# A change to a kernel

A Trainium2 kernel in raw Bass. Each change is traced through the code before it is run; then its result is given, and at the end why.

## The inputs

From the reference program:

~~~python
D_MODEL = 1024
BATCH = 1
SEQ = 256
DEPTH = 2
N_RET_HEADS = 4
RET_HEAD_DIM = 128
RET_WIDTH = N_RET_HEADS * RET_HEAD_DIM
POOL_WINDOWS = (2, 4, 8, 16)
POOL_GROUP_DIM = 128
POOL_WIDTH = len(POOL_WINDOWS) * POOL_GROUP_DIM
MIX_WIDTH = RET_WIDTH + POOL_WIDTH
IN_WIDTH = 4 * RET_WIDTH + POOL_WIDTH
CHUNK = 128
ROPE_BASE = 10000.0
CONV_WIDTH = 31
D_FF = -(-8 * D_MODEL // (3 * 256)) * 256
EPS = 1e-6
N_EVEN = (DEPTH + 1) // 2
N_ODD = DEPTH // 2
N_MIXERS = 2
CONV_WIDTH_2 = 3
HEAD_DIM = 64
N_Q_HEADS = D_MODEL // HEAD_DIM
N_KV_HEADS = 4
GROUP = N_Q_HEADS // N_KV_HEADS
WINDOW = 128
BLOCK = 128
D_FF_2 = ((8 * D_MODEL // 3 + 255) // 256) * 256
QKV_WIDTH = (N_Q_HEADS + 2 * N_KV_HEADS) * HEAD_DIM
N_CONV_LAYERS = (DEPTH + 1) // 2
N_ATTN_LAYERS = DEPTH // 2
_drawn_inputs = setup_inputs
def setup_inputs(seed=0):
    out = dict(first_inputs(seed))
    for name, value in second_inputs(seed + 1).items():
        if name != "x":
            out[name + "_2"] = value
    return out
def setup_inputs(seed=0):
    import zlib
    import numpy as np
    out = dict(_drawn_inputs(seed))
    spreads = {}
    factors = {'conv_b_pw1': 7.315,
     'conv_b_dw': 3.604,
     'conv_ln_b': 7.818,
     'conv_b_pw2': 4.713,
     'attn_q_gain_2': 5.508,
     'attn_k_gain_2': 7.588,
     'attn_sinks_2': 74.83}
    for name, (base, spread) in spreads.items():
        noise = np.random.default_rng([zlib.crc32(name.encode()), seed]).standard_normal(out[name].shape)
        drawn = base * np.exp(spread * noise) if base else spread * noise
        out[name] = __import__('jax').numpy.asarray(drawn.astype(out[name].dtype))
    for name, factor in factors.items():
        out[name] = (out[name] * factor).astype(out[name].dtype)
    return out
~~~

## The kernel

This version passes the check below. Parts that the changes do not touch are left out, as marked.

~~~python
from contextlib import ExitStack
import numpy as np
import concourse.bass as bass
from concourse import mybir
F32 = mybir.dt.float32
F32R = mybir.dt.float32r
I32 = mybir.dt.int32
ALU = mybir.AluOpType
ACT = mybir.ActivationFunctionType
AX = mybir.AxisListType
P = 128
D = 1024
T = 256
KD = D // P
# ... lines 15 to 21 left out
SCR = 12190
# ... lines 23 to 31 left out
for _name, _n in (("mix_g", 16), ("inv", 1), ("sgn", 1), ("ffn_g", 16), ("fin_g", 8), ("ret_g", 4), ("pool_s", 4), ("b_pw1", 16),
                  ("b_dw", 8), ("ln_g", 8), ("ln_b", 8), ("b_pw2", 8), ("w_c3", 24),
# ... lines 34 to 53 left out
G_CI, G_CO, G_F2 = 1472, 1664, 1728
# ... lines 55 to 68 left out
def upto(g):
    assert g in MARKS
    return int(MARKED[g])
# ... lines 72 to 75 left out
def halves(ap):
    return ap.rearrange("p (a b) -> p a b", a=2)
# ... lines 78 to 80 left out
        out[i] = n
        n += c
    return out
PAIRED = (1, 5, 7)
H_AT = tally((i, 4 if i in PAIRED else 8) for i in range(1, 9))
ADD_AT = tally((i, 1 if i == 0 else 14 if i == 4 else 7) for i in range(8))
SQ_AT = tally((i, (0, 8, 8, 8, 16, 8, 8, 8)[i]) for i in range(8))
RBC_AT = tally((i, 0 if i == 6 else 1) for i in range(8))
FFN_OF = {2: 0, 4: 1, 6: 2, 8: 3}
FH_AT = tally((s, KD if s % 2 == 0 else KF) for s in range(8))
RET_ORDER = (4, 5, 6, 7, 0, 1, 2, 3)
LAST_LATE = (0, 1, 2, 3, 4, 5, 6, 8, 9, 10, 11, 12, 13, 14, 7, 15)
def h_done(i, k):
    return H_AT[i] + (k // 2 if i in PAIRED else k) + 1
def x_done(i, k):
    return KD * i + k + 1
def f_done(s, n):
    return FH_AT[s] + n + 1
UP_BANKS = (0, 1, 6, 2)
PAIRS = (0, 6, 4)
# ... lines 101 to 107 stand in the diff
def att_banks():
    order = [("v", 0, 0), ("s", 3, 0), ("s", 3, 1), ("v", 1, 0)]
    for p in range(2, 8):
        order += [("w", p, 0), ("w", p, 1)]
        if p < 6:
            order += [("s", p + 2, 0), ("s", p + 2, 1)]
        order.append(("v", p, 0))
        if p == 3:
            order.append(("t", 3, 0))
    free = (7, 0, 1, 6)
    at = {key: free[n % 4] for n, key in enumerate(order)}
    before = {key: order[n - 4] if n >= 4 else (("s", 2, 0), ("x", 0, 0), ("x", 1, 0), ("w", 1, 0))[n]
              for n, key in enumerate(order)}
    at.update({("s", 0, 0): 7, ("s", 0, 1): 4, ("s", 1, 0): 5, ("s", 1, 1): 3, ("s", 2, 0): 7, ("s", 2, 1): 5,
               ("w", 0, 0): 6, ("w", 0, 1): 2, ("w", 1, 0): 6, ("w", 1, 1): 3,
               ("t", 0, 0): 3, ("t", 1, 0): 7, ("t", 2, 0): 4})
    before.update({("s", 0, 0): ("m", 6, 0), ("s", 0, 1): ("k", 0, 0), ("s", 1, 0): ("k", 1, 0), ("s", 1, 1): ("t", 0, 0),
                   ("s", 2, 0): ("t", 1, 0), ("s", 2, 1): ("s", 1, 0),
                   ("w", 0, 0): ("n", 1, 0), ("w", 0, 1): ("n", 1, 0), ("w", 1, 0): ("w", 0, 0), ("w", 1, 1): ("s", 1, 1),
                   ("t", 0, 0): None, ("t", 1, 0): ("s", 0, 0), ("t", 2, 0): ("s", 0, 1)})
    return at, before
ATT_BANK, ATT_BEFORE = att_banks()
class Own:
    def __init__(self, sem):
        self.sem, self.n = sem, 0
    def mark(self, instruction):
        instruction.then_inc(self.sem, 1)
        self.n += 1
        return self.n
def model_kernel(nc, w, poolw, xT, pos, cols, rows, consts, convs, shifts, out):
    ctx = ExitStack()
    with ctx:
        def sb(name, shape, dt=F32):
            return ctx.enter_context(nc.sbuf_tensor(name, shape, dt))
        def sem(name):
            return ctx.enter_context(nc.semaphore(name))
        raw_t = sb("raw_t", [P, RAW, CHUNK])
        hi_t = sb("hi_t", [P, RING, PIECE], F32R)
        lo_t = sb("lo_t", [P, RING, PIECE], F32R)
        h = sb("h", [P, KD, T])
        x2 = sb("x2", [P, KD, 2, T], F32R)
        f2 = sb("f2", [P, KF, 2, T], F32R)
        xh, xl, fh, fl = x2[:, :, 0, :], x2[:, :, 1, :], f2[:, :, 0, :], f2[:, :, 1, :]
        cst = sb("cst", [P, NCONST])
        col = sb("col", [P, NCOL])
        row = sb("row", [P, NROW])
        cv = sb("cv", [P, NCONV])
        pw = sb("pw", [P, 4, P])
        one = sb("one", [P, P])
        mh = sb("mh", [P, 32])
        rbc = sb("rbc", [P, T])
        rb2 = sb("rb2", [P, T])
        ssum = sb("ssum", [P, T])
        sq = sb("sq", [P, 2, T])
        part = sb("part", [P, 1])
        st = sb("st", [P, 6, 2])
        ssum2 = sb("ssum2", [P, T])
        gg = sb("gg", [P, KD])
        scr = sb("scr", [P, SCR])
        banks = ctx.enter_context(nc.psum_tensor("banks", [P, 8, 512], F32))
# ... lines 168 to 171 left out
        s_hi, s_lo, s_tiles = sem("hi"), sem("lo"), sem("tiles")
# ... lines 173 to 176 left out
        s_spread, s_rbc = sem("spread"), sem("rbc")
        s_fh, s_fl = sem("fh"), sem("fl")
        dv, pl = Own(sem("dve_own")), Own(sem("pool_own"))
        def colv(name, i):
            return col[:, COLS[name] + i:COLS[name] + i + 1]
        def scratch(off, n):
            return scr[:, off:off + n]
        GAIN = {0: ("mix_g", 0), 1: ("ffn_g", 0), 2: ("mix_g", 8), 3: ("ffn_g", 8),
                5: ("ffn2_g", 0), 6: ("mix2_g", 8), 7: ("ffn2_g", 8)}
        def gain(i, k):
            return gg[:, k:k + 1] if i == 4 else colv(GAIN[i][0], GAIN[i][1] + k)
# ... lines 188 to 238 left out
        def early_hi(e, k):
            e.wait_ge(s_first[max(k // 2 + 1, min(k, 1)) if k else 0], 16)
            e.activation(early_half(hi_t, k), early_raw(k), ACT.Copy).then_inc(s_hi if k % 2 else s_hi_half, 1)
        def early_lo(e, k):
            e.wait_ge(s_hi if k % 2 else s_hi_half, k // 2 + 1)
            e.tensor_tensor(early_half(lo_t, k), early_raw(k), early_half(hi_t, k).bitcast(F32),
                            ALU.subtract).then_inc(s_lo if k % 2 else s_lo_half, 1)
        def split_hi(e, p):
            arrived(e, p)
            if p >= RING:
                e.wait_ge(s_tiles, upto(8 * (p - RING) + 7))
            e.activation(hi_t[:, p % RING, :], raw_of(p), ACT.Copy).then_inc(s_hi, 1)
        def split_lo(e, p):
            if p >= RING:
                e.wait_ge(s_tiles, upto(8 * (p - RING) + 7))
            e.wait_ge(s_hi, p + 1)
            e.tensor_tensor(lo_t[:, p % RING, :], raw_of(p), hi_t[:, p % RING, :].bitcast(F32),
                            ALU.subtract).then_inc(s_lo, 1)
        hi_next, lo_next = [RING], [EARLY + 1]
        def hi_to(e, c):
            while hi_next[0] < PIECES and 8 * (hi_next[0] - 4) + 3 <= c:
                split_hi(e, hi_next[0])
                hi_next[0] += 1
        def lo_to(e, c):
            while lo_next[0] < PIECES and 8 * (lo_next[0] - 3) + 3 <= c:
                split_lo(e, lo_next[0])
                lo_next[0] += 1
        def act_xh(e, i, k):
            if i:
                e.wait_ge(s_h, h_done(i, k))
            e.activation(xh[:, k, :], h[:, k, :], ACT.Copy, scale=gain(i, k)).then_inc(s_xh, 1)
        def dve_xl(e, i, k):
            e.wait_ge(s_xh, x_done(i, k))
            e.scalar_tensor_tensor(xl[:, k, :], h[:, k, :], gain(i, k), xh[:, k, :].bitcast(F32), ALU.mult,
                                   ALU.subtract).then_inc(s_xl, 1)
        def act_square(e, i, k):
            two = i == 4
            for n, (dst, by) in enumerate(((ssum, {}), (ssum2, {"scale": colv("fin_g", k)}))[:1 + two]):
# ... lines 277 to 297 left out
        def piece(e, g):
            p, r = divmod(g, 8)
            return p % RING, r
        def tile(e, g, dst, k, parts, first, last, arrives=None):
            slot, r = piece(e, g)
            c = slice(r * P, (r + 1) * P)
            if r == 0:
                e.wait_ge(s_hi, g // 8 + 1)
            if arrives:
                e.wait_ge(*arrives[0])
            e.matmul(dst, hi_t[:, slot, c], parts[:, k, 0, :], start=first, stop=False, skip_group_check=True)
            if arrives:
                e.wait_ge(*arrives[1])
            e.matmul(dst, hi_t[:, slot, c], parts[:, k, 1, :], start=False, stop=False, skip_group_check=True)
            if r == 0:
                e.wait_ge(s_lo, g // 8 + 1)
            m = e.matmul(dst, lo_t[:, slot, c], parts[:, k, 0, :], start=False, stop=last, skip_group_check=True)
            if g in MARKS:
                m.then_inc(s_tiles, 1)
        def broad_run(e, g, to, ks, parts, last_k, arrives=None, order=None, low_to=None, low_first=False):
            n = len(to)
            def high():
                for j in order or range(n):
                    slot, r = piece(e, g + j)
                    if r == 0:
                        e.wait_ge(s_hi, (g + j) // 8 + 1)
                    if arrives and (j == 0 or ks[j] != ks[j - 1]):
                        e.wait_ge(*arrives(ks[j])[0])
                        e.wait_ge(*arrives(ks[j])[1])
                    m = e.matmul(halves(banks[:, to[j], :]), hi_t[:, slot, r * P:(r + 1) * P], parts[:, ks[j], :, :],
                                 start=ks[j] == 0 and not low_first, stop=low_first and ks[j] == last_k, skip_group_check=True)
                    if low_first and g + j in MARKS:
                        m.then_inc(s_tiles, 1)
                if low_to is not None:
                    m.then_inc(s_high_sums, 1)
            def low():
                own = low_to is not None
                for j in range(n):
                    slot, r = piece(e, g + j)
                    if r == 0:
                        e.wait_ge(s_lo, (g + j) // 8 + 1)
                    m = e.matmul(banks[:, low_to if own else to[j], 0:T], lo_t[:, slot, r * P:(r + 1) * P], parts[:, ks[j], 0, :],
                                 start=(own or low_first) and ks[j] == 0, stop=not low_first and ks[j] == last_k,
                                 skip_group_check=True)
                    if not low_first and g + j in MARKS:
                        m.then_inc(s_tiles, 1)
            if low_first:
                low()
                high()
            else:
                high()
                low()
        def strip(e, g, dsts, k, first, last, arrives=None):
# ... lines 351 to 365 left out
            if g + 3 in MARKS:
                m.then_inc(s_tiles, 1)
        def x_of(i, k):
            return (s_xh, x_done(i, k)), (s_xl, x_done(i, k))
        def f_of(s, n):
            return (s_fh, f_done(s, n)), (s_fl, f_done(s, n))
# ... lines 372 to 375 left out
        def pe_col_sums(e, i):
            ps = banks[:, rms_bank(i), :]
            e.wait_ge(s_ssum, squares_in(i))
            if i == 0:
                e.wait_ge(s_cst, 16)
            for n, sums in enumerate((ssum, ssum2)[:2 if i == 4 else 1]):
                for a in range(2):
                    c = 2 * n + a
                    m = e.transpose(ps[:, c * P:(c + 1) * P], sums[:, a * P:(a + 1) * P], ident)
            m.then_inc(s_col_sums, 1)
        def dve_mean(e, i):
            e.wait_ge(s_col_sums, i + 1)
            ps = banks[:, rms_bank(i), :]
            n = dv.mark(e.tensor_reduce(st[:, 0, :], by_half(ps[:, 0:T]), AX.X, ALU.add))
            if i == 4:
                n = dv.mark(e.tensor_reduce(st[:, 2, :], by_half(ps[:, T:2 * T]), AX.X, ALU.add))
# ... lines 392 to 403 left out
        def pe_spread(e, i):
            ps = banks[:, rms_bank(i), :]
            e.wait_ge(s_pow, i + 1)
            if i == 0:
                e.wait_ge(s_cst, 16)
            if i == 4:
                spread_tokens(e, ps[:, 0:T], 3)
                spread_tokens(e, ps[:, T:2 * T], 1).then_inc(s_spread, 1)
            else:
                spread_tokens(e, ps[:, 0:T], 1).then_inc(s_spread, 1)
        def dve_rbc(e, i):
            e.wait_ge(s_spread, RBC_AT[i] + 1)
            e.tensor_copy(rbc[:, :], banks[:, rms_bank(i), 0:T]).then_inc(s_rbc, 1)
            e.wait_ge(s_rbc, RBC_AT[i] + 1)
        s_high_sums = sem("high_sums")
        s_side, s_up, s_scaled, s_silu, s_gated = sem("side"), sem("up"), sem("scaled"), sem("silu"), sem("gated")
        t_ring = [scratch(n * 512, 512) for n in range(3)]
        s_ring = [scratch(1536 + n * T, T) for n in range(2)]
        m_ring = [scratch(2048 + n * T, T) for n in range(2)]
        b_ring = [scratch(2560 + n * 512, 512) for n in range(2)]
        def pair_of(u, half):
            return banks[:, PAIRS[u % 3]:PAIRS[u % 3] + 2, half * T:(half + 1) * T]
        def pe_ffn(e, f):
            i, g0, s = 2 * f + 1, G_FFN[f], 2 * f + 1
            both = [PAIRS[v] + t for v in range(WIDE) for t in range(2)]
            for first, n in ((0, 2), (2, 2), (4, 2), (6, 1), (7, 1)):
                broad_run(e, g0 + 4 * first, both * n, [k for k in range(first, first + n) for _ in both], x2, KD - 1,
                          lambda k: x_of(i, k))
            for u in range(WIDE, KF):
                if u >= len(PAIRS):
                    e.wait_ge(s_up, KF * f + u - len(PAIRS) + 1)
                if u == 2:
                    pe_col_sums(e, i)
                broad_run(e, g0 + 16 * u, [PAIRS[u % 3]] * KD + [PAIRS[u % 3] + 1] * KD, [*range(KD), *range(KD)], x2, KD - 1,
                          low_first=u % 2 == 0)
                if u == 2:
                    pe_spread(e, i)
            for n in range(KD):
                if n >= 3:
                    e.wait_ge(s_h, h_done(i + 1, n - 3))
                for first, last in ((0, 16), (16, KF)) if n == 0 else ((0, KF),):
                    broad_run(e, g0 + UP_TILES + KF * n + first, [DOWN_BANKS[n % 3]] * (last - first), range(first, last), f2,
                              KF - 1, (lambda k: f_of(s, k)) if n == 0 else None, None, LOW_BANK if n == KD - 1 else None, n % 2 == 1 and n < KD - 1)
        def dve_ffn(e, f):
# ... lines 448 to 453 left out
            def low(u):
                e.wait_ge(s_fh, f_done(s, u))
                e.tensor_tensor(fl[:, u, :], m_ring[u % 2], fh[:, u, :].bitcast(F32), ALU.subtract).then_inc(s_fl, 1)
            def add(u):
                e.wait_ge(s_side, KF * f + u + 1)
                e.tensor_tensor(halves(t_ring[u % 3]), pair_of(u, 0), halves(b_ring[u % 2]), ALU.add).then_inc(s_up, 1)
# ... lines 460 to 465 left out
            for u in range(KF):
# ... lines 467 to 470 left out
                both = halves(t_ring[u % 3])
                e.wait_ge(s_up, KF * f + u + 1)
                e.tensor_tensor(both, both, stretch(rbc[:, :], 1, 2), ALU.mult).then_inc(s_scaled, 1)
# ... lines 474 to 488 left out
            for n in range(KD):
# ... lines 490 to 493 left out
                else:
                    e.wait_ge(s_tiles, upto(c - 1))
                ps = banks[:, DOWN_BANKS[n % 3], :]
                m = dv.mark(e.tensor_tensor(h[:, n, :], ps[:, 0:T], h[:, n, :], ALU.add))
                e.wait_ge(dv.sem, m)
                m = e.tensor_tensor(h[:, n, :], ps[:, T:2 * T], h[:, n, :], ALU.add)
                if n == KD - 1:
                    m = dv.mark(m)
                    lo_to(e, c)
                    e.wait_ge(dv.sem, m)
                    e.wait_ge(s_tiles, upto(c - 1))
# ... lines 505 to 513 left out
        def act_ffn(e, f):
            i, g0, s = 2 * f + 1, G_FFN[f], 2 * f + 1
            def high(u):
                e.wait_ge(s_gated, KF * f + u + 1)
                e.activation(fh[:, u, :], m_ring[u % 2], ACT.Copy).then_inc(s_fh, 1)
            def side(u):
                e.wait_ge(s_tiles, upto(g0 + 16 * max(u, 1) + 15))
                if u >= 2:
                    e.wait_ge(s_up, KF * f + u - 1)
                e.activation(halves(b_ring[u % 2]), pair_of(u, 1), ACT.Copy).then_inc(s_side, 1)
            hi_to(e, g0 + 32)
            side(0)
            side(1)
            for u in range(KF):
                c = g0 + max(16 * (u + 1), 48)
                hi_to(e, c)
                if u >= WIDE:
                    side(u)
                if u < KF - 1:
                    hi_to(e, c + 3)
# ... lines 534 to 537 left out
                if u:
# ... lines 539 to 541 left out
                    hi_to(e, c + (11 if u > 1 else 3))
            hi_to(e, g0 + UP_TILES + 19)
            for n in range(KD):
                c = g0 + UP_TILES + KF * (n + 1)
                hi_to(e, c)
                if i + 1 < 8:
                    act_xh(e, i + 1, n)
                    if n < KD - 1:
                        hi_to(e, c + 10)
# ... lines 551 to 566 left out
        def dve_out(e, s, g0, n_outer, bias=None):
# ... lines 568 to 572 left out
            for pair in range(4):
                c = g0 + 8 * n_outer + (8 - n_outer) * (2 * pair + 2)
                lo_to(e, c)
                e.wait_ge(s_tiles, upto(c - 1))
                ps = banks[:, OUT_BANKS[pair], :]
                if bias is None:
                    both = h[:, 2 * pair:2 * pair + 2, :]
                    e.tensor_tensor(both, halves(ps), both, ALU.add).then_inc(s_h, 1)
                else:
                    for j in (2 * pair, 2 * pair + 1):
                        e.scalar_tensor_tensor(h[:, j, :], ps[:, (j % 2) * T:(j % 2 + 1) * T], colv(bias, j), h[:, j, :],
# ... lines 584 to 587 left out
        def act_out(e, s, g0, n_outer):
            i = s + 1
            for pair in range(4):
                c = g0 + 8 * n_outer + (8 - n_outer) * (2 * pair + 2)
                hi_to(e, c)
# ... lines 593 to 597 left out
        in_sq = scratch(6 * T, 8 * T).rearrange("p (a b) -> p a b", a=8)
# ... lines 599 to 602 left out
        def act_start(e):
            e.dma_start(col[:, 0:FIRST_COLS], cols[:, 0:FIRST_COLS]).then_inc(s_col0, 16)
            e.wait_ge(s_one, 1)
            e.activation(st[:, 5, 0:1], one[:, 0:1], ACT.Copy)
# ... lines 607 to 613 left out
            for half in range(2):
                e.activation(in_sq[:, 4 * half:4 * half + 4, :], h[:, 4 * half:4 * half + 4, :], ACT.Square).then_inc(s_in_sq, 1)
                split_hi(e, EARLY + half)
            e.wait_ge(s_col, 16)
            e.wait_ge(s_gg, 1)
        def dve_start(e):
# ... lines 620 to 625 left out
            n = dv.mark(e.tensor_copy(w0, posi))
            e.wait_ge(s_col0, 16)
            e.wait_ge(dv.sem, n)
            n = dv.mark(e.tensor_scalar(w1, w0, colv("inv", 0), None, ALU.mult))
            e.wait_ge(dv.sem, n)
            n = dv.mark(e.tensor_scalar(kk, w1, float(1 / TWO_PI), MAGIC, ALU.mult, ALU.add))
            e.wait_ge(dv.sem, n)
            n = dv.mark(e.tensor_scalar(kk, kk, MAGIC, None, ALU.subtract))
            e.wait_ge(s_col, 16)
            e.tensor_tensor(gg[:, :], col[:, COLS["fin_g"]:COLS["fin_g"] + KD],
# ... lines 636 to 638 left out
            q = dv.mark(e.tensor_tensor(in_sq[:, 0:4, :], in_sq[:, 0:4, :], in_sq[:, 4:8, :], ALU.add))
            e.wait_ge(dv.sem, q)
            q = dv.mark(e.tensor_tensor(in_sq[:, 0:2, :], in_sq[:, 0:2, :], in_sq[:, 2:4, :], ALU.add))
            e.wait_ge(dv.sem, q)
            e.tensor_tensor(ssum[:, :], in_sq[:, 0, :], in_sq[:, 1, :], ALU.add).then_inc(s_ssum, 1)
            for c in (P1, P2):
                e.wait_ge(dv.sem, n)
                n = dv.mark(e.scalar_tensor_tensor(w1, kk, -c, w1, ALU.mult, ALU.add))
            lo_to(e, 35)
            dve_mean(e, 0)
            for c in (P3, P4):
                e.wait_ge(dv.sem, n)
                n = dv.mark(e.scalar_tensor_tensor(w1, kk, -c, w1, ALU.mult, ALU.add))
# ... lines 652 to 685 left out
        def pe_first_tiles(e, k):
            half, at = k % 2, k // 2 + 1
            dsts = [banks[:, v, t * T:(t + 1) * T] for v in range(2) for t in range(2)]
            cols_of = [slice((4 * half + j) * P, (4 * half + j + 1) * P) for j in range(4)]
            e.wait_ge(s_hi if half else s_hi_half, at)
# ... lines 691 to 698 left out
            e.wait_ge(s_lo if half else s_lo_half, at)
# ... lines 700 to 702 left out
            if half:
                m.then_inc(s_tiles, 1)
        def pe_retention(e):
            for k in range(KD):
                pe_first_tiles(e, k)
            for u in range(2, 4):
                for t in range(2):
                    for k in range(KD):
                        c = 16 * u + 8 * t + k
                        if c == 52:
                            pe_col_sums(e, 0)
                        if c == 60:
                            pe_spread(e, 0)
                        tile(e, G_QK + c, banks[:, u, t * T:(t + 1) * T], k, x2, k == 0, k == KD - 1)
            for k in range(KD):
                strip(e, G_V + 4 * k, (banks[:, 4, :], banks[:, 5, :]), k, k == 0, k == KD - 1)
            for u in range(2):
                e.wait_ge(s_qk, u + 1)
                for t in range(2):
                    for k in range(KD):
                        tile(e, G_U + 16 * u + 8 * t + k, banks[:, u, t * T:(t + 1) * T], k, x2, k == 0, k == KD - 1)
            for u in range(2):
                e.wait_ge(s_qk, u + 3)
                for t in range(2):
                    for k in range(KD):
                        c = 16 * u + 8 * t + k
                        tile(e, G_G + c, banks[:, 2 + u, t * T:(t + 1) * T], k, x2, k == 0, k == KD - 1)
# ... lines 730 to 744 left out
            for pr in range(2):
                e.wait_ge(s_fl, f_done(0, 2 * pr + 1))
# ... lines 747 to 754 left out
        def pe_pool(e, half):
            ps = banks[:, half, :]
            e.wait_ge(s_pw, 16)
            e.wait_ge(s_u, half + 1)
            e.wait_ge(s_y, 2 * half + 2)
            for a in range(2):
                gi = 2 * half + a
# ... lines 762 to 770 left out
        def act_retention(e):
            hi_to(e, 51)
            e.activation(st[:, 5, 0:1], one[:, 0:1], ACT.Sin)
            e.wait_ge(s_angle, 2)
            e.activation(sin, w1, ACT.Sin, scale=colv("sgn", 0))
            e.activation(cos, w0, ACT.Sin).then_inc(s_sines, 1)
            for u, c in zip(range(4), (51, 59, 67, 75)):
                hi_to(e, c)
                ps = banks[:, u, :]
                e.wait_ge(s_tiles, upto(16 * max(u, 1) + 15))
                if u >= 2:
                    e.wait_ge(s_qk, u - 1)
                e.activation(tb[u % 2][0:64], ps[64:128], ACT.Copy)
                e.activation(tb[u % 2][64:128], ps[0:64], ACT.Copy).then_inc(s_swap, 1)
            def gates(u):
                e.wait_ge(s_g, u + 1)
                e.activation(gs[:, 2 * u:2 * u + 2, :], halves(ta[u]), ACT.Silu).then_inc(s_gs, 1)
            for half in range(2):
                hi_to(e, G_G + 12 + 12 * half)
                e.wait_ge(s_pp, half + 1)
                for a in range(2):
                    gi = 2 * half + a
                    e.activation(fh[:, 4 + gi, :], banks[:, half, a * T:(a + 1) * T], ACT.Copy,
                                 scale=colv("pool_s", gi)).then_inc(s_fh, 1)
                if half == 0:
                    gates(0)
            hi_to(e, G_G + 32)
# ... lines 798 to 801 left out
            hi_to(e, G_MO + 28)
            for hd in range(4):
                e.wait_ge(s_o, hd + 1)
                e.activation(fh[:, hd, :], oT[:, hd, :], ACT.Copy).then_inc(s_fh, 1)
        def dve_retention(e):
# ... lines 807 to 809 left out
            e.tensor_tensor(cosr, cos, rbc[:, :], ALU.mult)
            tables = dv.mark(e.tensor_tensor(sinr, sin, rbc[:, :], ALU.mult))
            for u, c in zip(range(4), (51, 67, 75, 83)):
# ... lines 813 to 817 left out
                e.tensor_tensor(halves(ta[u % 2]), halves(ps), stretch(cosr, 1, 2), ALU.mult)
                n = dv.mark(e.tensor_tensor(halves(tb[u % 2]), halves(tb[u % 2]), stretch(sinr, 1, 2), ALU.mult))
                e.wait_ge(dv.sem, n)
                e.tensor_tensor(qk[:, 2 * u:2 * u + 2, :], halves(ta[u % 2]), halves(tb[u % 2]), ALU.add).then_inc(s_qk, 1)
            lo_to(e, 96)
            e.wait_ge(s_tiles, upto(G_V + 31))
            def values(a):
                m = vm[:, 4 * a:4 * a + 4]
                n = dv.mark(e.tensor_reduce(m, by_head(banks[:, 4 + a, :]), AX.X, ALU.add))
                e.wait_ge(dv.sem, n)
                n = dv.mark(e.tensor_scalar(m, m, st[:, 1, a:a + 1], 1.0 / P, ALU.mult, ALU.mult))
                e.wait_ge(dv.sem, n)
                e.scalar_tensor_tensor(by_head(vt[:, a, :]), by_head(banks[:, 4 + a, :]), st[:, 1, a:a + 1],
                                       stretch(m, 2, P), ALU.mult, ALU.subtract).then_inc(s_v, 1)
            def upper(u):
                e.wait_ge(s_tiles, upto(G_U + 16 * u + 15))
                e.tensor_tensor(up[:, 2 * u:2 * u + 2, 16:UPW], halves(banks[:, u, :]), stretch(rbc[:, :], 1, 2),
                                ALU.mult).then_inc(s_u, 1)
            def window(gi):
                e.wait_ge(s_win, gi + 1)
                e.scalar_tensor_tensor(y_ap[gi], wide[(0, 0, 1, 1)[gi]][:, 16:UPW], 1.0 / (2 << gi), up[:, gi, 16:UPW],
                                       ALU.mult, ALU.subtract).then_inc(s_y, 1)
# ... lines 840 to 845 left out
            def pooled_low(half):
                e.wait_ge(s_fh, f_done(0, 2 * half + 1))
                for a in range(2):
                    gi = 2 * half + a
                    e.scalar_tensor_tensor(fl[:, 4 + gi, :], banks[:, half, a * T:(a + 1) * T], colv("pool_s", gi),
                                           fh[:, 4 + gi, :].bitcast(F32), ALU.mult, ALU.subtract).then_inc(s_fl, 1)
            def gates(u):
                e.wait_ge(s_tiles, upto(G_G + 16 * u + 15))
                e.tensor_tensor(halves(ta[u]), halves(banks[:, 2 + u, :]), stretch(rbc[:, :], 1, 2),
# ... lines 855 to 879 left out
            for a in range(2):
                e.wait_ge(s_osq, a + 1)
                n = dv.mark(e.tensor_reduce(gst[:, 4 * a:4 * a + 4], by_head(osq[a]), AX.X, ALU.add))
# ... lines 883 to 890 left out
            def low(hd):
                e.wait_ge(s_fh, f_done(0, 4 + hd))
                e.tensor_tensor(fl[:, hd, :], oT[:, hd, :], fh[:, hd, :].bitcast(F32), ALU.subtract).then_inc(s_fl, 1)
            for hd in range(4):
                e.wait_ge(s_turned, hd // 2 + 1)
                e.wait_ge(s_gs, hd // 2 + 1)
                e.scalar_tensor_tensor(oT[:, hd, :], banks[:, hd // 2, (hd % 2) * T:(hd % 2 + 1) * T], colv("ret_g", hd),
# ... lines 898 to 902 left out
        def pool_retention(e):
            pl.mark(e.memset(up[:, :, 0:16], 0.0))
# ... lines 905 to 908 left out
            for gi in range(4):
                e.wait_ge(s_u, gi // 2 + 1)
                cur = up[:, gi, :]
                for s in range(gi + 1):
# ... lines 913 to 918 left out
                    pl.mark(e.tensor_tensor(dst[:, low:UPW], cur[:, low:UPW], cur[:, low - sh:UPW - sh], ALU.add))
# ... lines 920 to 930 left out
        u_r = [scratch(n * US_C, US_C) for n in range(NU)]
        C0 = NU * US_C
        ct_r = [scratch(C0 + n * 512, 512) for n in range(2)]
        cs_r = [scratch(C0 + 1024 + n * T, T) for n in range(2)]
        C1 = C0 + 1024 + 2 * T
        dw = scratch(C1, 8 * T).rearrange("p (a b) -> p a b", a=8)
        C2 = C1 + 8 * T
        NQ = 4
        dsq = scratch(C2, NQ * T).rearrange("p (a b) -> p a b", a=NQ)
        sum_q = scratch(C2 + NQ * T, T)
# ... lines 941 to 944 left out
        diags = [scratch(C3 + n * PIECE, PIECE) for n in range(NE)]
        assert C3 + NE * PIECE <= SCR and NS * 8 * SW <= (KF - KD) * 2 * T
        crows = [sq[:, n, :] for n in range(2)]
        cb = pw[:, :, :].rearrange("p a b -> p (a b)")
        shift, sum_d = ssum2[:, :], rb2[:, :]
# ... lines 950 to 960 left out
        def c_pair(u, half):
            return banks[:, CPAIRS[u % 3]:CPAIRS[u % 3] + 2, half * T:(half + 1) * T]
# ... lines 963 to 980 left out
        def pe_conformer(e):
            for u in range(KD):
                if u >= len(CPAIRS):
                    e.wait_ge(s_cup, u - len(CPAIRS) + 1)
                if u == 1:
                    pe_col_sums(e, 2)
                if u == 2:
                    pe_spread(e, 2)
                broad_run(e, G_PW1 + 16 * u, [CPAIRS[u % 3]] * KD + [CPAIRS[u % 3] + 1] * KD, [*range(KD), *range(KD)], x2, KD - 1,
                          (lambda k: x_of(2, k)) if u == 0 else None, LAST_LATE if u == 0 else range(2 * KD))
# ... lines 991 to 1066 left out
        def act_conformer(e):
# ... lines 1068 to 1075 left out
            def conv_out(u):
# ... lines 1077 to 1079 left out
                e.activation(crows[u % 2], banks[:, CONV_BANKS[u], 0:T], ACT.Copy).then_inc(s_crow, 1)
            for u in range(KD):
                c = G_PW1 + 16 * (u + 1)
                hi_to(e, c)
                e.wait_ge(s_tiles, upto(c - 1))
                if u:
                    e.wait_ge(s_cup, u)
                e.activation(halves(cb), c_pair(u, 1), ACT.Copy).then_inc(s_cside, 1)
                if u < KD - 1:
                    hi_to(e, c + 3)
                for v in ((), (0, 1))[u == 1] if u < 2 else (u,):
# ... lines 1091 to 1093 left out
                    e.activation(cs_r[v % 2], ct_r[v % 2][:, T:2 * T], ACT.Sigmoid,
                                 bias=colv("b_pw1", 8 + v)).then_inc(s_sig, 1)
# ... lines 1096 to 1100 left out
                if u == 6:
                    hi_to(e, c + 11)
# ... lines 1103 to 1106 left out
            hi_to(e, G_PW2)
# ... lines 1108 to 1118 left out
            e.activation(crows[last % 2][:, 0:P], banks[:, CONV_BANKS[last], 0:P], ACT.Copy).then_inc(s_crow, 1)
            e.wait_ge(s_conv, KD)
            e.activation(crows[last % 2][:, P:T], banks[:, LAST_HALF, P:T], ACT.Copy).then_inc(s_crow, 1)
# ... lines 1122 to 1124 left out
            for j in range(KD):
                if j == 4:
                    hi_to(e, G_PW2 + 20)
                e.wait_ge(s_cn, j + 1)
                if j >= NQ:
                    e.wait_ge(s_fl, f_done(2, j - NQ))
                e.activation(dsq[:, j % NQ, :], dw[:, j, :], ACT.Silu, scale=colv("ln_g", j),
                             bias=colv("ln_b", j)).then_inc(s_cz, 1)
                e.wait_ge(s_cz, j + 1)
                e.activation(fh[:, j, :], dsq[:, j % NQ, :], ACT.Copy).then_inc(s_fh, 1)
# ... lines 1135 to 1140 left out
        def dve_conformer(e):
            def add(u):
# ... lines 1143 to 1145 left out
                e.tensor_tensor(halves(ct_r[u % 2]), c_pair(u, 0), halves(cb), ALU.add).then_inc(s_cup, 1)
            def scale(u):
                both = halves(ct_r[u % 2])
                e.wait_ge(s_cup, u + 1)
                if u < KD - 1:
                    e.tensor_tensor(both, both, stretch(rbc[:, :], 1, 2), ALU.mult).then_inc(s_cscaled, 1)
                    return
                e.tensor_tensor(both[:, 1, :], both[:, 1, :], rbc[:, :], ALU.mult).then_inc(s_cscaled, 1)
                n = dv.mark(e.tensor_tensor(both[:, 0, :], both[:, 0, :], rbc[:, :], ALU.mult))
                e.wait_ge(dv.sem, n)
            def glu(u):
# ... lines 1157 to 1161 left out
                assert u - NU < KD - 3
# ... lines 1163 to 1165 left out
                e.scalar_tensor_tensor(to, by_token(ct_r[u % 2][:, 0:T]), colv("b_pw1", u), by_token(cs_r[u % 2]),
                                       ALU.add, ALU.mult).then_inc(s_cu, 1)
            def take(u):
# ... lines 1169 to 1171 left out
                if u < 2:
                    e.tensor_scalar(to, ps, colv("b_dw", u), None, ALU.add).then_inc(s_dw, 1)
                else:
                    by = shift.rearrange("p (j o) -> p j o", o=2)
                    e.scalar_tensor_tensor(to, ps, colv("b_dw", u), by, ALU.add, ALU.subtract).then_inc(s_dw, 1)
# ... lines 1177 to 1190 left out
            scale(0)
            scale(1)
            glu(0)
            glu(1)
            for u in range(2, KD):
# ... lines 1196 to 1198 left out
                scale(u)
# ... lines 1200 to 1208 left out
                if u == 6:
# ... lines 1210 to 1212 left out
                    e.tensor_tensor(dw[:, 0:2, :], dw[:, 0:2, :], stretch(shift, 1, 2), ALU.subtract).then_inc(s_cen, 1)
# ... lines 1214 to 1232 left out
            n = dv.mark(e.tensor_tensor(st[:, 4, :], st[:, 2, :], st[:, 2, :], ALU.mult))
            e.wait_ge(s_cstat, 2)
            e.wait_ge(dv.sem, n)
            e.scalar_tensor_tensor(st[:, 0, :], banks[:, STAT_BANKS[1], 0:2], EPS, st[:, 4, :], ALU.add,
                                   ALU.subtract).then_inc(s_cmean, 1)
            for j in range(KD):
                if j == 4:
                    lo_to(e, G_PW2 + 20)
                e.wait_ge(s_csp, 1)
                n = dv.mark(e.tensor_tensor(dw[:, j, :], dw[:, j, :], banks[:, NORM_BANKS[0], 0:T], ALU.subtract))
                e.wait_ge(s_csp, 2)
                e.wait_ge(dv.sem, n)
                e.tensor_tensor(dw[:, j, :], banks[:, NORM_BANKS[1], 0:T], dw[:, j, :], ALU.mult).then_inc(s_cn, 1)
                if j:
                    low(e, j - 1)
            low(e, KD - 1)
        def low(e, j):
            e.wait_ge(s_fh, f_done(2, j))
            e.tensor_tensor(fl[:, j, :], dsq[:, j % NQ, :], fh[:, j, :].bitcast(F32), ALU.subtract).then_inc(s_fl, 1)
        def pool_conformer(e):
            e.wait_ge(s_fl, f_done(1, KF - 1))
            e.memset(scr[:, 0:NU * US_C], 0.0).then_inc(s_cpad, 1)
            pool_pow(e, 2)
            e.wait_ge(s_cmean, 1)
            e.tensor_tensor(st[:, 1, :], st[:, 0, :], mh[:, 0:2], ALU.pow).then_inc(s_cpow, 1)
# ... lines 1258 to 1304 stand in the diff
            lo_to(e, G_CI + 48)
            e.wait_ge(s_spread, RBC_AT[4] + 1)
            e.tensor_copy(r1b, banks[:, RMS_BANK, 0:T])
            n = dv.mark(e.tensor_copy(rbc[:, :], banks[:, RMS_BANK, T:2 * T]))
# ... lines 1309 to 1342 stand in the diff
            for n in range(2):
                e.memset(su_r[n][:, 0:8], 0.0).then_inc(s_spad, 1)
            e.wait_ge(s_mean, 5)
            n = pl.mark(e.tensor_tensor(st[:, 3, :], st[:, 0, :], mh[:, 0:2], ALU.pow))
            e.wait_ge(pl.sem, n)
            n = pl.mark(e.tensor_tensor(st[:, 4, :], st[:, 3, :], st[:, 3, :], ALU.mult))
            e.wait_ge(pl.sem, n)
            n = pl.mark(e.tensor_tensor(st[:, 4, :], st[:, 4, :], st[:, 2, :], ALU.mult))
            e.wait_ge(pl.sem, n)
            n = pl.mark(e.tensor_scalar(st[:, 4, :], st[:, 4, :], EPS, None, ALU.add))
            e.wait_ge(pl.sem, n)
# ... lines 1354 to 1359 stand in the diff
        kd_flat = scratch(A0 + 3072, 1024)
        kd = kd_flat.rearrange("p (a b) -> p a b", a=2)
        qT = scratch(A0 + 4096, 8 * T).rearrange("p (a b) -> p a b", a=8)
        kT = scratch(A0 + 6144, 4 * T).rearrange("p (a b) -> p a b", a=4)
        sc = [halves(scratch(A0 + 7168 + 772 * n, 772)) for n in range(2)] + [halves(kd_flat[:, 0:772])]
        A1 = A0 + 7168 + 1544
        pT = [halves(scratch(A1 + 768 * n, 768)) for n in range(2)]
        A2 = A1 + 1536
        small = [scratch(A2 + 8 * n, 8) for n in range(3)]
        qg = scratch(A2 + 24, 1)
        roots = [scratch(A2 + 32 + 32 * n, 32) for n in range(3)]
        sqb = [scratch(A2 + 128 + 512 * n, 512) for n in range(2)]
        assert A2 + 128 + 1024 <= SCR
        negd = cst[:, C_NEG:C_NEG + 384]
        s_qg, s_qv, s_nsq, s_nms, s_npow, s_qn = sem("qg"), [sem(f"qv{a}") for a in range(2)], sem("nsq"), sem("nms"), sem("npow"), sem("qn")
        s_kd, s_tq, s_qT, s_tk, s_kT = sem("kd"), sem("tq"), sem("qT"), sem("tk"), sem("kT")
        s_sink, s_sc, s_biased, s_nm, s_exp, s_div = (
            sem("sink"), sem("sc"), sem("biased"), sem("nm"), sem("exp"), sem("div"))
        s_tw, s_pT, s_val = sem("tw"), sem("pT"), sem("val")
        s_vv = [sem(f"vv{a}") for a in range(2)]
        def heads(ap):
            return ap.rearrange("p (a b) -> p a b", b=64)
        def att_bank(e, *key):
            before = ATT_BEFORE[key]
            if before is not None:
# ... lines 1385 to 1389 left out
                elif what == "v":
                    e.wait_ge(s_fl, f_done(6, p))
# ... lines 1392 to 1402 left out
        def pe_project(e, g0, dst, i, middle=None):
            for k in range(KD):
                if middle and k in middle:
                    middle[k]()
                strip(e, g0 + 4 * k, dst, k, k == 0, k == KD - 1, x_of(i, k) if g0 == G_S1 else None)
# ... lines 1408 to 1416 left out
        def pe_k_transposes(e):
            e.wait_ge(s_kd, 4)
            for half in range(2):
                ps = banks[:, 4 + half, :]
                for g in range(2):
                    for a in range(2):
                        n = 2 * half + g
# ... lines 1424 to 1458 left out
        def pe_attention(e):
# ... lines 1460 to 1463 left out
            pe_col_sums(e, 6)
# ... lines 1465 to 1485 left out
        def act_q_copy(e, t):
            e.wait_ge(s_tq, t + 1)
            e.activation(qT[:, 2 * t:2 * t + 2, :], halves(banks[:, ATT_BANK["t", t, 0], :]), ACT.Copy,
                         scale=qg).then_inc(s_qT, 1)
# ... lines 1490 to 1497 left out
        def act_weights(e, p):
            for odd in range(2):
# ... lines 1500 to 1502 left out
                e.activation(pT[p % 2][:, odd, :], banks[:, ATT_BANK["w", p, odd], 0:384], ACT.Copy).then_inc(s_pT, 1)
        def act_values(e, p):
            e.wait_ge(s_val, p + 1)
            e.activation(fh[:, p, :], banks[:, ATT_BANK["v", p, 0], 0:T], ACT.Copy).then_inc(s_fh, 1)
        def act_attention(e):
            def strip_squares(c, bs):
                e.wait_ge(s_tiles, upto((G_S1, G_S2)[c] + 31))
                for a in range(2):
                    if c:
                        e.wait_ge(s_nms, 2 * c + a - 1)
                    e.activation(sqb[a], banks[:, bs[a], :], ACT.Square, scale=st[:, 1, a:a + 1]).then_inc(s_nsq, 1)
            hi_to(e, G_S1 + 32)
            e.wait_ge(s_pow, 7)
            strip_squares(0, (0, 1))
            hi_to(e, G_S2 + 24)
            for half in range(2):
                e.wait_ge(s_tk, half + 1)
                e.activation(kT[:, 2 * half:2 * half + 2, :], halves(banks[:, 4 + half, :]), ACT.Copy,
                             scale=colv("k_g", 0)).then_inc(s_kT, 1)
# ... lines 1522 to 1524 left out
            hi_to(e, G_S3 + 8)
# ... lines 1526 to 1530 left out
            hi_to(e, G_S3 + 16)
            act_q_copy(e, 2)
            act_weights(e, 0)
            e.wait_ge(s_tiles, upto(G_S3 + 31))
            e.activation(qv[:, 0, 256:512], banks[:, 0, 256:512], ACT.Copy, scale=st[:, 1, 0:1]).then_inc(s_vv[0], 1)
            e.activation(qv[:, 0, 0:256], banks[:, 0, 0:256], ACT.Copy, scale=st[:, 1, 0:1]).then_inc(s_qv[0], 1)
# ... lines 1537 to 1540 left out
            hi_to(e, G_S3 + 24)
# ... lines 1542 to 1548 left out
            hi_to(e, G_S3 + 32)
            for p in range(2, 8):
                act_weights(e, p)
                hi_to(e, G_WO + (7 * (p - 1) + 4) // 8 * 8)
# ... lines 1553 to 1559 left out
        def dve_attention(e):
            def norm_mean(c, a, width):
                r = roots[c][:, 16 * a:16 * a + 16]
                e.wait_ge(s_nsq, 2 * c + a + 1)
                m = dv.mark(e.tensor_reduce(r[:, 0:width], heads(sqb[a][:, 0:64 * width]), AX.X, ALU.add))
# ... lines 1565 to 1575 left out
            e.wait_ge(s_fl, f_done(5, KF - 1))
            e.tensor_scalar(qg, colv("q_g", 0), 0.125, None, ALU.mult).then_inc(s_qg, 1)
# ... lines 1578 to 1599 left out
            e.wait_ge(s_tiles, upto(G_S3 + 31))
# ... lines 1601 to 1639 left out
        def dve_divide(e, p):
            s, den = sc[p % 3], small[p % 3][:, 4:8]
            e.wait_ge(s_exp, 2 * p + 2)
            n = dv.mark(e.reciprocal(den, den))
# ... lines 1644 to 1649 left out
        def dve_values(e, p):
            e.wait_ge(s_fh, f_done(6, p))
            e.tensor_tensor(fl[:, p, :], banks[:, ATT_BANK["v", p, 0], 0:T], fh[:, p, :].bitcast(F32),
                            ALU.subtract).then_inc(s_fl, 1)
# ... lines 1654 to 1831 left out
~~~

## The check

Each version is built for the chip and then run in the instruction-level simulator with its race detector on. The run must end, and the outputs must be finite and agree with the reference within bounds. A version can fail by a data race, a semaphore race, a deadlock, NaN or inf, wrong values, a read of memory that it has not written, or a refusal by the build. The simulator fills memory that was never written with NaN and refuses most reads of bytes that still belong to an earlier tile.

## Change 1, to the kernel above

~~~diff
--- before.py
+++ after.py
@@ -101,7 +101,8 @@
 DOWN_BANKS = (3, 7, 6)
 LOW_BANK = 5
 OUT_BANKS = (2, 3, 4, 5)
-SHORT_BANKS = (2, 3, 4, 0, 1, 6)
+BX_BANKS = (0, 2)
+C_BANKS = (4, 6)
 RMS_BANK = 7
 def rms_bank(i):
     return 2 if i % 2 or i == 2 else RMS_BANK
@@ -1258,47 +1259,58 @@
         US = 8 + T
         su_r = [scratch(n * US, US) for n in range(2)]
         S0 = 2 * US
-        sb_r = [scratch(S0 + n * T, T) for n in range(2)]
-        sc_r = [scratch(S0 + 2 * T + n * T, T) for n in range(2)]
-        sy_r = [scratch(S0 + 4 * T + n * T, T) for n in range(2)]
+        sx_r = [scratch(S0 + n * 512, 512) for n in range(2)]
+        S1 = S0 + 1024
+        sd_r = [scratch(S1 + n * 512, 512) for n in range(2)]
+        S2 = S1 + 1024
+        sb_r, sc_r, sy_r, yr_r, cd_r = ([scratch(S2 + (2 * i + n) * T, T) for n in range(2)] for i in range(5))
+        assert S2 + 10 * T <= SCR - T
         r1b = scratch(SCR - T, T)
-        s_spad, s_sc1, s_su, s_stap, s_sy, s_sgate, s_res = (
-            sem("spad"), sem("sc1"), sem("su"), sem("stap"), sem("sy"), sem("sgate"), sem("res"))
+        s_spad, s_su, s_stap, s_sy, s_sgate, s_res = (
+            sem("spad"), sem("su"), sem("stap"), sem("sy"), sem("sgate"), sem("res"))
+        s_bxside, s_cside2, s_bx, s_sb, s_yr, s_sc1 = (
+            sem("bxside"), sem("cside2"), sem("bx"), sem("sb"), sem("yr"), sem("sc1"))
+        def bx_pair(j, half):
+            b = BX_BANKS[j % 2]
+            return banks[:, b:b + 2, half * T:(half + 1) * T]
         def pe_short(e):
-            for u in range(16):
-                j = u // 2
-                n_banks = len(SHORT_BANKS)
-                if u >= n_banks:
-                    e.wait_ge(s_sc1 if u % 2 else s_su, (u - n_banks) // 2 + 1)
-                for t in range(2 - u % 2):
-                    for k in range(KD):
-                        half, of = divmod(LAST_LATE[8 * t + k], KD) if u == 0 else (t, k)
-                        c = 24 * j + 16 * (u % 2) + 8 * half + of
-                        if c == 24:
-                            pe_col_sums(e, 4)
-                        if c == 48:
-                            pe_spread(e, 4)
-                        tile(e, G_CI + c, banks[:, SHORT_BANKS[u % n_banks], half * T:(half + 1) * T], of, x2,
-                             of == 0 and (u > 0 or half == 0), of == KD - 1, x_of(4, of) if u == 0 else None)
-            e.wait_ge(s_su, KD)
+            for j in range(KD):
+                if j == 1:
+                    pe_col_sums(e, 4)
+                if j == 2:
+                    pe_spread(e, 4)
+                if j >= 2:
+                    e.wait_ge(s_bx, j - 1)
+                b = BX_BANKS[j % 2]
+                broad_run(e, G_CI + 24 * j, [b] * KD + [b + 1] * KD, [*range(KD), *range(KD)], x2, KD - 1,
+                          (lambda k: x_of(4, k)) if j == 0 else None, LAST_LATE if j == 0 else None)
+                if j >= 2:
+                    e.wait_ge(s_sc1, j - 1)
+                broad_run(e, G_CI + 24 * j + 16, [C_BANKS[j % 2]] * KD, range(KD), x2, KD - 1, low_first=True)
+            e.wait_ge(s_bx, KD)
             e.wait_ge(s_sc1, KD - 1)
             pe_out_blocks(e, 4, G_CO, N_SHORT, range(KD), 0, 8 * N_SHORT)
             pe_out_rest(e, 4, G_CO, N_SHORT, range(KD))
-        def short_c(u):
-            return G_CI + max(24 * (u // 2) + (16, 24)[u % 2], 48)
         def act_short(e):
-            for u in range(16):
-                j = u // 2
-                hi_to(e, short_c(u))
-                if u % 2 == 0:
-                    e.wait_ge(s_su, j + 1)
-                    if j >= 2:
-                        e.wait_ge(s_sgate, j - 1)
-                    e.activation(sy_r[j % 2], su_r[j % 2][:, 6:6 + T], ACT.Copy, scale=colv("w_c3", j)).then_inc(s_stap, 1)
-                else:
-                    hi_to(e, short_c(u) + 3)
-                    e.wait_ge(s_sgate, j + 1)
-                    e.activation(fh[:, j, :], sc_r[j % 2], ACT.Copy).then_inc(s_fh, 1)
+            for j in range(KD):
+                c = G_CI + max(24 * j + 16, 48)
+                hi_to(e, c)
+                e.wait_ge(s_tiles, upto(G_CI + 24 * j + 15))
+                if j >= 2:
+                    e.wait_ge(s_bx, j - 1)
+                e.activation(halves(sd_r[j % 2]), bx_pair(j, 1), ACT.Copy).then_inc(s_bxside, 1)
+                hi_to(e, c + 8)
+                e.wait_ge(s_su, j + 1)
+                if j >= 2:
+                    e.wait_ge(s_yr, j - 1)
+                e.activation(sy_r[j % 2], su_r[j % 2][:, 6:6 + T], ACT.Copy, scale=colv("w_c3", j)).then_inc(s_stap, 1)
+                e.wait_ge(s_tiles, upto(G_CI + 24 * j + 23))
+                if j >= 2:
+                    e.wait_ge(s_sc1, j - 1)
+                e.activation(cd_r[j % 2], banks[:, C_BANKS[j % 2], T:2 * T], ACT.Copy).then_inc(s_cside2, 1)
+                hi_to(e, G_CI + max(24 * j + 24, 48) + 3)
+                e.wait_ge(s_sgate, j + 1)
+                e.activation(fh[:, j, :], sc_r[j % 2], ACT.Copy).then_inc(s_fh, 1)
         def dve_short(e):
             lo_to(e, G_CI + 24)
             dve_mean(e, 4)
@@ -1309,34 +1321,35 @@
             e.wait_ge(dv.sem, n)
             e.tensor_tensor(rb2[:, :], rbc[:, :], rbc[:, :], ALU.mult).then_inc(s_rbc, 1)
             e.wait_ge(s_rbc, RBC_AT[4] + 1)
-            for u in range(16):
-                j = u // 2
-                c = short_c(u)
-                ps = banks[:, SHORT_BANKS[u % len(SHORT_BANKS)], :]
+            for j in range(KD):
+                c = G_CI + max(24 * j + 16, 48)
                 lo_to(e, c)
-                e.wait_ge(s_tiles, upto(G_CI + 24 * j + (15, 23)[u % 2]))
-                if u % 2 == 0:
-                    n = dv.mark(e.tensor_tensor(sb_r[j % 2], ps[:, 0:T], rb2[:, :], ALU.mult))
-                    e.wait_ge(dv.sem, n)
-                    if j == 0:
-                        e.wait_ge(s_spad, 2)
-                    e.tensor_tensor(su_r[j % 2][:, 8:US], ps[:, T:2 * T], sb_r[j % 2], ALU.mult).then_inc(s_su, 1)
-                    lo_to(e, c + 3)
-                    y, ub = sy_r[j % 2], su_r[j % 2]
-                    e.wait_ge(s_stap, j + 1)
-                    n = dv.mark(e.scalar_tensor_tensor(y, ub[:, 7:7 + T], colv("w_c3", 8 + j), y, ALU.mult, ALU.add))
-                    e.wait_ge(dv.sem, n)
-                    e.scalar_tensor_tensor(y, ub[:, 8:8 + T], colv("w_c3", 16 + j), y, ALU.mult, ALU.add).then_inc(s_sy, 1)
-                else:
-                    e.tensor_tensor(sc_r[j % 2], ps[:, 0:T], rbc[:, :], ALU.mult).then_inc(s_sc1, 1)
-                    lo_to(e, c + 3)
-                    e.wait_ge(s_sy, j + 1)
-                    e.wait_ge(s_sc1, j + 1)
-                    e.tensor_tensor(sc_r[j % 2], sc_r[j % 2], sy_r[j % 2], ALU.mult).then_inc(s_sgate, 1)
-                    lo_to(e, c + 11)
-                    e.wait_ge(s_fh, f_done(4, j))
-                    e.tensor_tensor(fl[:, j, :], sc_r[j % 2], fh[:, j, :].bitcast(F32), ALU.subtract).then_inc(s_fl, 1)
-                    e.scalar_tensor_tensor(h[:, j, :], h[:, j, :], colv("fin_g", j), r1b, ALU.mult, ALU.mult).then_inc(s_res, 1)
+                e.wait_ge(s_bxside, j + 1)
+                if j >= 2:
+                    e.wait_ge(s_sb, j - 1)
+                e.tensor_tensor(halves(sx_r[j % 2]), bx_pair(j, 0), halves(sd_r[j % 2]), ALU.add).then_inc(s_bx, 1)
+                lo_to(e, c + 3)
+                y, ub = sy_r[j % 2], su_r[j % 2]
+                e.wait_ge(s_sb, j + 1)
+                if j == 0:
+                    e.wait_ge(s_spad, 2)
+                e.tensor_tensor(ub[:, 8:US], sx_r[j % 2][:, T:2 * T], sb_r[j % 2], ALU.mult).then_inc(s_su, 1)
+                lo_to(e, c + 8)
+                e.wait_ge(s_stap, j + 1)
+                n = dv.mark(e.scalar_tensor_tensor(y, ub[:, 7:7 + T], colv("w_c3", 8 + j), y, ALU.mult, ALU.add))
+                e.wait_ge(dv.sem, n)
+                e.scalar_tensor_tensor(y, ub[:, 8:8 + T], colv("w_c3", 16 + j), y, ALU.mult, ALU.add).then_inc(s_sy, 1)
+                e.wait_ge(s_cside2, j + 1)
+                if j >= 2:
+                    e.wait_ge(s_fh, f_done(4, j - 2))
+                e.tensor_tensor(sc_r[j % 2], banks[:, C_BANKS[j % 2], 0:T], cd_r[j % 2], ALU.add).then_inc(s_sc1, 1)
+                e.wait_ge(s_sc1, j + 1)
+                e.wait_ge(s_yr, j + 1)
+                e.tensor_tensor(sc_r[j % 2], sc_r[j % 2], yr_r[j % 2], ALU.mult).then_inc(s_sgate, 1)
+                lo_to(e, G_CI + max(24 * j + 24, 48) + 11)
+                e.wait_ge(s_fh, f_done(4, j))
+                e.tensor_tensor(fl[:, j, :], sc_r[j % 2], fh[:, j, :].bitcast(F32), ALU.subtract).then_inc(s_fl, 1)
+                e.scalar_tensor_tensor(h[:, j, :], h[:, j, :], colv("fin_g", j), r1b, ALU.mult, ALU.mult).then_inc(s_res, 1)
             e.wait_ge(s_res, KD)
         def pool_short(e):
             e.wait_ge(s_fl, f_done(3, KF - 1))
@@ -1354,6 +1367,16 @@
             n = pl.mark(e.tensor_tensor(st[:, 5, :], st[:, 4, :], mh[:, 0:2], ALU.pow))
             e.wait_ge(pl.sem, n)
             e.tensor_tensor(st[:, 1, :], st[:, 3, :], st[:, 5, :], ALU.mult).then_inc(s_pow, 1)
+            e.wait_ge(s_rbc, RBC_AT[4] + 1)
+            for j in range(KD):
+                e.wait_ge(s_bx, j + 1)
+                if j >= 2:
+                    e.wait_ge(s_su, j - 1)
+                e.tensor_tensor(sb_r[j % 2], sx_r[j % 2][:, 0:T], rb2[:, :], ALU.mult).then_inc(s_sb, 1)
+                e.wait_ge(s_sy, j + 1)
+                if j >= 2:
+                    e.wait_ge(s_sgate, j - 1)
+                e.tensor_tensor(yr_r[j % 2], sy_r[j % 2], rbc[:, :], ALU.mult).then_inc(s_yr, 1)
         A0 = 0
         qn = scratch(A0, 2 * D).rearrange("p (a b) -> p a b", a=2)
         qv = scratch(A0 + 2048, 1024).rearrange("p (a b) -> p a b", a=2)
~~~

### Trace

1. The hunks in order.
 - Constants: `SHORT_BANKS` goes; `BX_BANKS = (0, 2)` and `C_BANKS = (4, 6)` come.
 - Scratch and semaphores: `sx_r`, `sd_r`, `yr_r`, `cd_r` are new, `sb_r`, `sc_r`, `sy_r` move; `s_bxside`, `s_cside2`, `s_bx`, `s_sb`, `s_yr` are new.
 - `pe_short`: per j, a 16-tile `broad_run` into banks b and b+1, then an 8-tile low-first run into a C bank.
 - `act_short`: copies the side halves out of PSUM, then the tap, then `fh`.
 - `dve_short`: adds the halves, then product, taps, gate, `fl` and `h`.
 - `pool_short`: gains the B·rb2 and y·rbc products.

2. Arithmetic. Does the split layout give the same values? The high matmul writes `halves(banks[...])`: columns 0:256 get hi·xh and 256:512 get hi·xl; low adds lo·xh to 0:256. `bx_pair(j, 0)` plus the side copy is therefore the full sum, with B in `sx_r[0:T]` and X in `sx_r[T:2T]`. Then sb = B·rb2 and su = X·sb, as before. Formerly the gate was (C·rbc)·y; it is now C·(y·rbc). The values agree up to rounding.

3. Written bits in the C run. With `low_first=True`, low k=0 has `start=True` on columns 0:T only, and high has no start. Could T:2T accumulate on stale data? The Trainium skill's PSUM page says that a first matmul clears bits over the whole 2 KiB bank for the quadrants written. High k=0 thus overwrites T:2T and adds on 0:T; later k accumulate. For j=0, `LAST_LATE` starts 0..6, 8..14, so k=0 leads in bank 0 (index 0) and in bank 1 (index 8). Both starts precede their accumulations.

4. Bank reuse at entry. The previous FFN used pairs 0/1, 6/7, 4/5, down banks 3, 7, 6, low bank 5 and, as `rms_bank(3)`, bank 2. Run j=0 waits `x_of(4, k)` for every k before its end, and `act_xh` waits `h_done(4, k)`; after k=7 every down bank has been read. Banks 0 and 1 were read by adds whose results fed the down matmuls. Column sums and spread for i=4 use `rms_bank(4)` = 7, which no new pair touches.

5. Bank reuse inside. PE j=2 rewrites banks 0,1 after `s_bx >= 1`. The add that raises it waited `s_bxside >= 1`, so both readers of j=0 are finished. At j=7 the wait is 6, the add of j=5. C at j=2 waits `s_sc1 >= 1`, and that add waited `s_cside2`. ACT and DVE never read one bank together, because each DVE read follows the ACT copy's semaphore. Out blocks use banks 2..5: `s_bx >= 8` covers j=7 in 2,3, and `s_sc1 >= 7` covers j=6 in bank 4. Bank 6 of j=7 is not in `OUT_BANKS`.

6. Scratch. US=264, so su ends at 528, sx at 1552, sd at 2576, and ten T-wide blocks end at 5136, below 11934. sd overlaps the old `s_ring`, `m_ring` and the first 16 columns of `b_ring`: ACT writes it after tiles to G_CI+15, hence after `x_of(4, 7)` and all FFN work. The next FFN overwrites sx, sd, sb and sc after DVE has waited `s_sb >= 8` and `s_yr >= 8` and `fl[7]` has fed the out matmuls.

7. Slot reuse, j=2 as the middle case.
 - sd[0]: ACT waits `s_bx >= 1`.
 - sx[0]: DVE waits `s_sb >= 1` for the Pool reader; its own X read preceded `s_su`, which ACT waited before the tap DVE then waited for.
 - sb[0]: Pool waits `s_su >= 1`.
 - sy[0]: ACT waits `s_yr >= 1`, which follows `s_sy`.
 - yr[0]: Pool waits `s_sgate >= 1`.
 - cd[0]: ACT waits `s_sc1 >= 1`.
 - sc[0]: DVE waits `f_done(4, 0)`; its own `fl` read is followed by a marked instruction and wait in trip 1.
 - su[0]: the tap of trip 0 was waited by `s_stap`, and DVE's second tap through `s_yr`.
 
 Trips 0 and 1 have first-use slots. Trip 7 uses counts of 6.

8. Read-after-write. DVE's X read of sx waits `s_sb >= j+1`, and Pool waited `s_bx >= j+1`, so the add is complete. The gate waits `s_sc1 >= j+1` and `s_yr >= j+1`. `fl` waits `fh`, which waited `s_sgate`. Pool reads rbc and rb2 after `s_rbc >= RBC_AT[4] + 1`; the rb2 product itself waited for rbc's mark. The left pads are covered by `s_spad >= 2` at j=0.

9. Deadlock through the weight ring. RING's value is left out; four pieces is the tight case suggested by `hi_to`. Pieces are numbered from G_CI/8. ACT at j=0, `hi_to(G_CI+48)`, needs piece 5 done, the end of C j=1; PE needs only col sums before it, and DVE's `lo_to(G_CI+24)` has supplied low pieces to 5. ACT then copies the side and calls `hi_to(+56)`, which needs piece 6, in BX j=2. That needs `s_pow`, which Pool raises without ACT's new work, and `s_bx >= 1`, which needs only the side copy already issued. Low pieces to 8 exist.

10. General trip: ACT at `hi_to(24j+24)` needs C j, which needs `s_sc1 >= j-1`, a DVE trip already past. `hi_to(24j+27)` needs piece 3j+3 of BX j+1, requiring `s_bx >= j`, also past. Low pieces to 3j+4 came from trip j-1's `+11` call. DVE's `lo_to(24j+35)` needs 3j+3 too. No cycle appears.

11. Last trip: ACT's `hi_to(+195)` needs the first G_CO piece before `fh[7]`. The old `short_c(15) + 3` was the same value, and the PE waits `s_bx >= 8`, `s_sc1 >= 7` are met without `fh[7]`. Before the last gate the low pieces now reach 26 rather than 27; a low piece 24 suffices unless the block in `pe_out_blocks`, whose body is left out, demands more.

12. Operands. Pool touches only SBUF. Each DVE add has one PSUM input, and shapes are [128,2,256] or [128,256]. The high output is 512 fp32, one bank. Marks G_CI+24j+15 and +23 were already asked of `upto`. Five more semaphores are used; the total cannot be formed from the printed lines.

13. Forecast: nothing followed leads to a failure. The riskiest new access is PE's rewrite of a bank pair with two readers, closed by `e.wait_ge(s_bx, j - 1)` with the add behind `s_bxside`. The remaining doubt is the hidden out block at the final ring wait.

Verdict before the run: it passes the check (chance of passing: 85 in 100).

### Result

The version passed the check. It also gave the right result on a Trainium2 chip.

## Why change 1 passed

A near version failed with a data race:

~~~text
PsumBankConflict: PSUM bank conflict (core 0): Activation READ(banks) and the earlier PE WRITE(banks) both use PSUM bank 4, partitions 0-31, and nothing orders them: the earlier instruction is PE instruction #3975 and engine Activation is only synchronized with PE instructions through #3957.
Prior Instruction I-11052 :  PE Matmult out=[dt.float32@banks_set+2304:[[4096, 128], [1, 256]]] in=[dt.float32r@f2_set:[[11264, 128], [1, 256]], dt.float32r@lo_t_set+4736:[[6144, 128], [1, 128]]] start_tensor_calc=False stop_tensor_calc=False tile_size=(128, 128) tile_position=(0, 0) 
[cut]
~~~

From that version to this one:

~~~diff
--- before.py
+++ after.py
@@ -103,5 +103,5 @@
 OUT_BANKS = (2, 3, 4, 5)
 BX_BANKS = (0, 2)
-C_BANKS = (6, 4)
+C_BANKS = (4, 6)
 RMS_BANK = 7
 def rms_bank(i):
~~~

Most exposed place: the hand-over from `pe_short` to its out projection, which writes `OUT_BANKS = (2, 3, 4, 5)` with only `e.wait_ge(s_bx, KD)` and `e.wait_ge(s_sc1, KD - 1)` as waits for the banks. The second wait reaches 7, so the C reads of j=0 to 6 are finished, but not those of j=7.

With `C_BANKS = (4, 6)`, j=7 uses `C_BANKS[1]` = 6, which no out tile writes. The last user of bank 4 is j=6, whose add raises `s_sc1` to 7 after `s_cside2` has shown ACT's copy done.

With `(6, 4)`, j=7 sits in bank 4 and the same waits leave it open. The message fits: PE #3975 writes offset 2304 = 4·512 + 256, bank 4 columns 256:512, from `f2` and `lo_t`. That is an out-projection low product. Activation is synchronized with PE only through #3957. The reader is likely trip 7's `e.activation(cd_r[j % 2], banks[:, C_BANKS[j % 2], T:2 * T], ACT.Copy)`; the message prints no reading instruction.

The rule: every reader of a PSUM bank × 32-partition quadrant must finish before PE rewrites that bank × quadrant. It comes from the message and the skill's PSUM page, which adds that overlap raises `PSUM_COLLISION` on trn2. Even without overlap, C of j=7 could be overwritten. The near version on a chip: not run.

The trace in hindsight. Step 5 decided it: `s_sc1 >= 7` covers j=6 in bank 4, and bank 6 of j=7 is not in `OUT_BANKS`. The near version breaks exactly there, though step 13 ranked the BX pair rewrite as riskiest. Step 9 rested on a guess, "four pieces is the tight case"; the message's `lo_t` row of 6144 elements at 1024 per piece gives six, a looser ring. Step 11 leaned on the left-out body of `pe_out_blocks`. The pass settles both ring doubts for this build, and the chip result agrees. Step 12's semaphore total is settled too, since the build accepted it.

To carry over. When double-buffered PSUM banks are re-chosen and a following phase starts after waiting for all but the last trip, work out which bank the last trip lands in by parity. Check that the following phase does not write it before its readers finish.
